# Layer start re-scheduled: parameter loads, the first row norm, and the mix rows moved ahead of the end of the memory projection

A Trainium2 kernel in raw Bass, reviewed for correctness before it was run.

## The reference

~~~python
import jax, jax.numpy as jnp
from jax import lax
import numpy as np
D_MODEL = 1024
BATCH = 1
SEQ = 256
DEPTH = 2
N_MEM = 256
EPS = 1e-6
NEG = -1e30
NSA_HEAD_DIM = 64
NSA_HEADS = (D_MODEL // 2) // NSA_HEAD_DIM
NSA_KV_GROUPS = 2
NSA_Q_WIDTH = NSA_HEADS * NSA_HEAD_DIM
NSA_KV_WIDTH = NSA_KV_GROUPS * NSA_HEAD_DIM
L_CMP = 32
D_CMP = 16
CMP_HIDDEN = 2 * NSA_HEAD_DIM
L_SLC = 64
N_SLC_SEL = 16
WINDOW = 512
Q_BLOCK = 128
FORCE_BONUS = 1.0e3
SGU_WIDTH = D_MODEL // 4
SGU_GROUPS = 4
SGU_CHUNK = 128
POOL_WIDTH = D_MODEL // 4
POOL_WINDOWS = (2, 4, 8, 16)
N_BRANCH = 3
IN_SPLITS = (NSA_Q_WIDTH, 6 * NSA_KV_WIDTH, 3 * NSA_HEADS, 2 * SGU_WIDTH, POOL_WIDTH, N_BRANCH * D_MODEL)
IN_WIDTH = NSA_Q_WIDTH + 6 * NSA_KV_WIDTH + 3 * NSA_HEADS + 2 * SGU_WIDTH + POOL_WIDTH + N_BRANCH * D_MODEL
XA_HEADS = 4
XA_HEAD_DIM = 128
XA_WIDTH = XA_HEADS * XA_HEAD_DIM
PEER_HEADS = 8
PEER_KEYS = 128
PEER_EXPERTS = PEER_KEYS * PEER_KEYS
PEER_QDIM = 128
PEER_TOPK = 16
PEER_BLOCK = 128
kernel_name = "hybrid_nsa_sgu_pool_peer_block"
def rms_norm(x, g):
    xf = x.astype(jnp.float32)
    y = xf * lax.rsqrt(jnp.mean(xf * xf, axis=-1, keepdims=True) + EPS)
    return (y * g).astype(x.dtype)
def layer_norm(x, g, b):
    xf = x.astype(jnp.float32)
    mu = jnp.mean(xf, axis=-1, keepdims=True)
    var = jnp.mean(jnp.square(xf - mu), axis=-1, keepdims=True)
    return ((xf - mu) * lax.rsqrt(var + EPS) * g + b).astype(x.dtype)
def masked_softmax(s, mask):
    s = jnp.where(mask, s.astype(jnp.float32), NEG)
    e = jnp.exp(s - jnp.max(s, axis=-1, keepdims=True)) * mask
    return e / jnp.maximum(jnp.sum(e, axis=-1, keepdims=True), 1e-30)
def nsa_attention(q, kv, gate_logits, q_norm, k_norm, cmp_pe, cmp_w1, cmp_w2):
    B, S, H, dk = q.shape
    G = NSA_KV_GROUPS
    R = H // G
    scale = dk ** -0.5
    q = rms_norm(q, q_norm)
    n_cmp = (S - L_CMP) // D_CMP + 1
    cmp_idx = np.arange(n_cmp)[:, None] * D_CMP + np.arange(L_CMP)[None, :]
    kv_raw = jnp.moveaxis(kv[:, :, 0:2], 2, 0)
    blocks = kv_raw[:, :, cmp_idx] + cmp_pe[:, None, None, :, None, :]
    hid = jax.nn.gelu(jnp.einsum('cbnlgd,clde->cbnge', blocks, cmp_w1))
    comp = jnp.einsum('cbnge,ced->cbngd', hid, cmp_w2)
    k_c = rms_norm(comp[0], k_norm[0])
    v_c = comp[1]
    cmp_end = jnp.asarray(np.arange(n_cmp) * D_CMP + L_CMP - 1)
    n_slc = S // L_SLC
    n_sel = min(N_SLC_SEL, n_slc)
    c0 = np.arange(n_cmp)[:, None] * D_CMP
    s0 = np.arange(n_slc)[None, :] * L_SLC
    overlap = np.minimum(c0 + L_CMP, s0 + L_SLC) - np.maximum(c0, s0)
    cmp_to_slc = jnp.asarray(np.maximum(overlap, 0) / D_CMP, dtype=jnp.float32)
    k_s = rms_norm(kv[:, :, 2], k_norm[1]).reshape(B, n_slc, L_SLC, G, dk).transpose(0, 3, 1, 2, 4)
    v_s = kv[:, :, 3].reshape(B, n_slc, L_SLC, G, dk).transpose(0, 3, 1, 2, 4)
    pad = ((0, 0), (WINDOW, 0), (0, 0), (0, 0))
    k_w = jnp.pad(rms_norm(kv[:, :, 4], k_norm[2]), pad)
    v_w = jnp.pad(kv[:, :, 5], pad)
    n_qb = S // Q_BLOCK
    q_blocks = q.reshape(B, n_qb, Q_BLOCK, G, R, dk).transpose(1, 0, 2, 3, 4, 5)
    g_blocks = jax.nn.sigmoid(gate_logits.astype(jnp.float32)).reshape(B, n_qb, Q_BLOCK, G, R, 3)
    g_blocks = g_blocks.transpose(1, 0, 2, 3, 4, 5)
    gather = jax.vmap(jax.vmap(lambda kb, i: kb[i]))
    def block(args):
        qb, qblk, gblk = args
        t = qb * Q_BLOCK + jnp.arange(Q_BLOCK)
        s = jnp.einsum('bqgrd,bngd->bgrqn', qblk, k_c) * scale
        p_c = masked_softmax(s, cmp_end[None, :] <= t[:, None])
        o_c = jnp.einsum('bgrqn,bngd->bqgrd', p_c.astype(v_c.dtype), v_c)
        imp = jnp.einsum('bgqn,nj->bgqj', jnp.sum(p_c, axis=2), cmp_to_slc)
        cur = t // L_SLC
        j = jnp.arange(n_slc)[None, :]
        forced = (j == 0) | (j == cur[:, None]) | (j == cur[:, None] - 1)
        sel_score = jnp.where(j <= cur[:, None], imp + FORCE_BONUS * forced, NEG)
        top_val, top_idx = lax.top_k(sel_score, n_sel)
        k_sel = gather(k_s, top_idx)
        v_sel = gather(v_s, top_idx)
        pos = top_idx[..., None] * L_SLC + jnp.arange(L_SLC)
        mask_s = (top_val[..., None] > 0.5 * NEG) & (pos <= t[:, None, None])
        s = jnp.einsum('bqgrd,bgqnld->bgrqnl', qblk, k_sel) * scale
        p_s = masked_softmax(s.reshape(B, G, R, Q_BLOCK, n_sel * L_SLC),
                             mask_s.reshape(B, G, 1, Q_BLOCK, n_sel * L_SLC)).reshape(s.shape)
        o_s = jnp.einsum('bgrqnl,bgqnld->bqgrd', p_s.astype(v_sel.dtype), v_sel)
        k_win = lax.dynamic_slice_in_dim(k_w, qb * Q_BLOCK, WINDOW + Q_BLOCK, axis=1)
        v_win = lax.dynamic_slice_in_dim(v_w, qb * Q_BLOCK, WINDOW + Q_BLOCK, axis=1)
        kpos = qb * Q_BLOCK - WINDOW + jnp.arange(WINDOW + Q_BLOCK)
        delta = t[:, None] - kpos[None, :]
        mask_w = (delta >= 0) & (delta < WINDOW) & (kpos[None, :] >= 0)
        s = jnp.einsum('bqgrd,bkgd->bgrqk', qblk, k_win) * scale
        p_w = masked_softmax(s, mask_w)
        o_w = jnp.einsum('bgrqk,bkgd->bqgrd', p_w.astype(v_win.dtype), v_win)
        o = (gblk[..., 0:1] * o_c + gblk[..., 1:2] * o_s + gblk[..., 2:3] * o_w)
        return o.astype(qblk.dtype)
    out = lax.map(block, (jnp.arange(n_qb), q_blocks, g_blocks))
    return out.transpose(1, 0, 2, 3, 4, 5).reshape(B, S, H * dk)
def spatial_gating(zg, ln_g, ln_b, w_s, b_s):
    B, S, _ = zg.shape
    zg = jax.nn.gelu(zg)
    u, v = jnp.split(zg, 2, axis=-1)
    v = layer_norm(v, ln_g, ln_b)
    n_ch = S // SGU_CHUNK
    v = v.reshape(B, n_ch, SGU_CHUNK, SGU_GROUPS, SGU_WIDTH // SGU_GROUPS)
    w = w_s * jnp.tril(jnp.ones((SGU_CHUNK, SGU_CHUNK), w_s.dtype))
    mixed = jnp.einsum('gts,bnsgc->bntgc', w, v) + b_s.T[:, :, None]
    return u * mixed.reshape(B, S, SGU_WIDTH)
def multiscale_pool(p, w_pool, scale):
    B, S, C = p.shape
    cg = C // len(POOL_WINDOWS)
    pf = p.astype(jnp.float32)
    csum = jnp.cumsum(pf, axis=1)
    csum_pad = jnp.pad(csum, ((0, 0), (1, 0), (0, 0)))
    pos = jnp.arange(S)
    outs = []
    for gi, w in enumerate(POOL_WINDOWS):
        sl = slice(gi * cg, (gi + 1) * cg)
        lower = jnp.pad(csum_pad[:, :S - w + 1, sl], ((0, 0), (w - 1, 0), (0, 0)))
        count = jnp.minimum(pos + 1, w).astype(jnp.float32)[None, :, None]
        outs.append((csum[:, :, sl] - lower) / count - pf[:, :, sl])
    d = jnp.stack(outs, axis=2)
    y = jnp.einsum('bsgc,gcd->bsgd', d, w_pool.astype(jnp.float32)).reshape(B, S, C) * scale
    return y.astype(p.dtype)
def memory_xattn(h, mem_h, wq, wk, wv, q_norm, k_norm, wo):
    B, S, _ = h.shape
    M = mem_h.shape[1]
    q = rms_norm((h @ wq).reshape(B, S, XA_HEADS, XA_HEAD_DIM), q_norm)
    k = rms_norm((mem_h @ wk).reshape(B, M, XA_HEADS, XA_HEAD_DIM), k_norm)
    v = (mem_h @ wv).reshape(B, M, XA_HEADS, XA_HEAD_DIM)
    s = jnp.einsum('bshd,bmhd->bhsm', q, k).astype(jnp.float32) * (XA_HEAD_DIM ** -0.5)
    p = jax.nn.softmax(s, axis=-1)
    o = jnp.einsum('bhsm,bmhd->bshd', p.astype(v.dtype), v).reshape(B, S, XA_WIDTH)
    return o @ wo
def peer_ffn(h, wq, keys1, keys2, u_tab, v_tab):
    B, S, D = h.shape
    half = PEER_QDIM // 2
    tokens = h.reshape(-1, PEER_BLOCK, D)
    def step(ht):
        T = ht.shape[0]
        q = (ht @ wq).reshape(T, PEER_HEADS, 2, half)
        s1 = jnp.einsum('thd,kd->thk', q[:, :, 0], keys1).astype(jnp.float32)
        s2 = jnp.einsum('thd,kd->thk', q[:, :, 1], keys2).astype(jnp.float32)
        v1, i1 = lax.top_k(s1, PEER_TOPK)
        v2, i2 = lax.top_k(s2, PEER_TOPK)
        cand = (v1[..., :, None] + v2[..., None, :]).reshape(T, PEER_HEADS, PEER_TOPK * PEER_TOPK)
        cv, ci = lax.top_k(cand, PEER_TOPK)
        a = jnp.take_along_axis(i1, ci // PEER_TOPK, axis=-1)
        b = jnp.take_along_axis(i2, ci % PEER_TOPK, axis=-1)
        e = a * PEER_KEYS + b
        g = jax.nn.softmax(cv, axis=-1)
        act = jax.nn.gelu(jnp.einsum('thkd,td->thk', u_tab[e], ht))
        return jnp.einsum('thk,thkd->td', (g * act).astype(ht.dtype), v_tab[e])
    return lax.map(step, tokens).reshape(B, S, D)
def setup_inputs(seed: int = 0) -> dict:
    key = jax.random.key(seed)
    ks = iter(jax.random.split(key, 40))
    f32 = jnp.float32
    L, D, dk = DEPTH, D_MODEL, NSA_HEAD_DIM
    cg = POOL_WIDTH // len(POOL_WINDOWS)
    def nrm(shape, scale):
        return jax.random.normal(next(ks), shape, f32) * scale
    def gain(shape):
        return 1.0 + 0.02 * jax.random.normal(next(ks), shape, f32)
    return {
        "x": nrm((BATCH, SEQ, D), 1.0),
        "mem": nrm((BATCH, N_MEM, D), 1.0),
        "mix_norm": gain((L, D)),
        "w_in": nrm((L, D, IN_WIDTH), D ** -0.5),
        "nsa_q_norm": gain((L, dk)),
        "nsa_k_norm": gain((L, 3, dk)),
        "cmp_pe": nrm((L, 2, L_CMP, dk), 0.5),
        "cmp_w1": nrm((L, 2, L_CMP, dk, CMP_HIDDEN), (L_CMP * dk) ** -0.5),
        "cmp_w2": nrm((L, 2, CMP_HIDDEN, dk), CMP_HIDDEN ** -0.5),
        "sgu_ln_g": gain((L, SGU_WIDTH)),
        "sgu_ln_b": nrm((L, SGU_WIDTH), 0.02),
        "sgu_w": nrm((L, SGU_GROUPS, SGU_CHUNK, SGU_CHUNK), SGU_CHUNK ** -0.5),
        "sgu_b": gain((L, SGU_GROUPS, SGU_CHUNK)),
        "pool_w": nrm((L, len(POOL_WINDOWS), cg, cg), cg ** -0.5),
        "pool_scale": gain((L, POOL_WIDTH)),
        "lift_a": nrm((L, NSA_Q_WIDTH, D), NSA_Q_WIDTH ** -0.5),
        "lift_b": nrm((L, SGU_WIDTH, D), SGU_WIDTH ** -0.5),
        "lift_c": nrm((L, POOL_WIDTH, D), POOL_WIDTH ** -0.5),
        "w_out": nrm((L, D, D), D ** -0.5),
        "xa_norm": gain((L, D)),
        "mem_norm": gain((L, D)),
        "xa_wq": nrm((L, D, XA_WIDTH), D ** -0.5),
        "xa_wk": nrm((L, D, XA_WIDTH), D ** -0.5),
        "xa_wv": nrm((L, D, XA_WIDTH), D ** -0.5),
        "xa_q_norm": gain((L, XA_HEAD_DIM)),
        "xa_k_norm": gain((L, XA_HEAD_DIM)),
        "xa_wo": nrm((L, XA_WIDTH, D), XA_WIDTH ** -0.5),
        "ffn_norm": gain((L, D)),
        "peer_wq": nrm((L, D, PEER_HEADS * PEER_QDIM), D ** -0.5),
        "peer_keys1": nrm((L, PEER_KEYS, PEER_QDIM // 2), (PEER_QDIM // 2) ** -0.5),
        "peer_keys2": nrm((L, PEER_KEYS, PEER_QDIM // 2), (PEER_QDIM // 2) ** -0.5),
        "peer_u": nrm((L, PEER_EXPERTS, D), D ** -0.5),
        "peer_v": nrm((L, PEER_EXPERTS, D), 0.25),
    }
def reference(x, mem, mix_norm, w_in, nsa_q_norm, nsa_k_norm, cmp_pe, cmp_w1, cmp_w2,
              sgu_ln_g, sgu_ln_b, sgu_w, sgu_b, pool_w, pool_scale, lift_a, lift_b, lift_c,
              w_out, xa_norm, mem_norm, xa_wq, xa_wk, xa_wv, xa_q_norm, xa_k_norm, xa_wo,
              ffn_norm, peer_wq, peer_keys1, peer_keys2, peer_u, peer_v):
    B, S, D = x.shape
    split_points = [int(c) for c in np.cumsum(IN_SPLITS)[:-1]]
    for l in range(DEPTH):
        h = rms_norm(x, mix_norm[l])
        z = h @ w_in[l]
        z_q, z_kv, z_g, z_sgu, z_pool, z_merge = jnp.split(z, split_points, axis=-1)
        o_a = nsa_attention(z_q.reshape(B, S, NSA_HEADS, NSA_HEAD_DIM),
                            z_kv.reshape(B, S, 6, NSA_KV_GROUPS, NSA_HEAD_DIM),
                            z_g.reshape(B, S, NSA_HEADS, 3),
                            nsa_q_norm[l], nsa_k_norm[l], cmp_pe[l], cmp_w1[l], cmp_w2[l])
        o_b = spatial_gating(z_sgu, sgu_ln_g[l], sgu_ln_b[l], sgu_w[l], sgu_b[l])
        o_c = multiscale_pool(z_pool, pool_w[l], pool_scale[l])
        gate = jax.nn.sigmoid(z_merge.astype(jnp.float32)).reshape(B, S, N_BRANCH, D).astype(x.dtype)
        merged = (gate[:, :, 0] * (o_a @ lift_a[l]) + gate[:, :, 1] * (o_b @ lift_b[l])
                  + gate[:, :, 2] * (o_c @ lift_c[l]))
        x = x + merged @ w_out[l]
        x = x + memory_xattn(rms_norm(x, xa_norm[l]), rms_norm(mem, mem_norm[l]),
                             xa_wq[l], xa_wk[l], xa_wv[l], xa_q_norm[l], xa_k_norm[l], xa_wo[l])
        x = x + peer_ffn(rms_norm(x, ffn_norm[l]), peer_wq[l], peer_keys1[l], peer_keys2[l],
                         peer_u[l], peer_v[l])
    return x
_drawn_inputs = setup_inputs
def setup_inputs(seed=0):
    import zlib
    import numpy as np
    out = dict(_drawn_inputs(seed))
    spreads = {}
    factors = {'nsa_q_norm': 7.905,
     'nsa_k_norm': 6.932,
     'sgu_ln_g': 4.647,
     'sgu_ln_b': 4.864,
     'sgu_b': 3.74,
     'pool_scale': 3.207,
     'xa_norm': 6.751,
     'mem_norm': 5.666,
     'xa_q_norm': 6.623,
     'xa_k_norm': 6.771,
     'ffn_norm': 3.818}
    for name, (base, spread) in spreads.items():
        noise = np.random.default_rng([zlib.crc32(name.encode()), seed]).standard_normal(out[name].shape)
        drawn = base * np.exp(spread * noise) if base else spread * noise
        out[name] = __import__('jax').numpy.asarray(drawn.astype(out[name].dtype))
    for name, factor in factors.items():
        out[name] = (out[name] * factor).astype(out[name].dtype)
    return out
~~~

## The kernel before

This version passed the check below.

Parts that the change does not touch are left out, as marked.

~~~python
from contextlib import ExitStack
import numpy as np
import concourse.bass as bass
from concourse import mybir
F32 = mybir.dt.float32
F32R = mybir.dt.float32r
BF16 = mybir.dt.bfloat16
U32 = mybir.dt.uint32
ALU = mybir.AluOpType
ACT = mybir.ActivationFunctionType
AX = mybir.AxisListType
P = 128
DEPTH, D, S, MEM = 2, 1024, 256, 256
EPS, NEG = 1e-6, -1e30
HEADS, DK, KVG = 8, 64, 2
PAIRS = HEADS // 2
L_CMP, D_CMP, CMP_HID = 32, 16, 128
N_CMP = (S - L_CMP) // D_CMP + 1
NP_ = 16
SGU_W, SGU_G, POOL_W = 256, 4, 256
WINDOWS = (2, 4, 8, 16)
XH, XD = 4, 128
PH, KEYS, TOPK = 8, 128, 16
T = S // P
KD = D // P
COL = 512
LOWEST = -3.0e38
PER_CHUNK = 2
SLOTS = 4
RAW = 4
HELD = RAW * PER_CHUNK
BLOCKS = (["mem_k", "mem_v", "z_q", "z_kv0", "z_kv1", "z_sgu"] + [f"z_m{i}" for i in range(6)]
          + ["lift_b0", "lift_c0", "lift_a0", "lift_b1", "lift_c1", "lift_a1"]
          + ["out0", "out1", "xq", "xo0", "xo1", "pq0", "pq1"])
DEPTH_OF = {"lift_a": 4, "lift_b": 2, "lift_c": 2, "xo": 4}
ROWS = dict(mem_k=("mem", 0), mem_v=("mem", 0), lift_a=("br", 0), lift_b=("br", 4), lift_c=("br", 6), out=("mg", 0),
            xq=("xa", 0), xo=("xo", 0), pq=("fu", 0))
SECOND = ("mg", "fu")
def pieces_of(block):
    return DEPTH_OF.get(block.rstrip("01"), KD)
ORDER = [(b, k) for b in BLOCKS for k in range(pieces_of(b))]
_at = ORDER.index(("out0", 0))
ORDER[_at:_at + 2 * KD] = [(b, 4 * half + k) for half in range(2) for b in ("out0", "out1") for k in range(4)]
PROJ = len(ORDER)
U_PIECES = V_PIECES = KEYS * 2
PIECES = PROJ + U_PIECES + V_PIECES
CHUNKS = PIECES // PER_CHUNK
LAST = {b: ORDER.index((b, pieces_of(b) - 1)) + 1 for b in BLOCKS}
SHARED = PROJ + U_PIECES + V_PIECES // 2
PARITY = {b: i % 2 for i, b in enumerate(BLOCKS)}
assert PROJ % HELD == 0
USES = [(f"mem_T{i}", i) for i in range(4)] + [(f"mix_T{i}", i) for i in range(4)]
USES += [("mk_T0", 0), ("mk_T1", 1), ("zg", 2), ("raw_T0", 0), ("raw_T1", 1), ("kn_T0", 2), ("kn_T1", 3),
         ("q_T0", 0), ("q_T1", 1), ("hid", 2), ("pool_d0", 0), ("pool_d1", 1), ("cmp_k", 2), ("cmp_v", 3),
         ("mixed", 0), ("pool_y", 1), ("kc_T", 2), ("cmp_s", 3)]
UNITS = [(t, br, j) for t in range(T) for br in range(2) for j in range(PAIRS)]
USES += [("s0", 0), ("s1", 1)]
for _u in range(len(UNITS)):
    USES += [(f"p_T{_u}", 2)]
    if _u + 2 < len(UNITS):
        USES += [(f"s{_u + 2}", _u % 2)]
    if _u % PAIRS == 0:
        USES += [(f"o{_u // PAIRS}", 3)]
    USES += {1: [("pc_T", 2)], 2: [("oc0", 2)], 3: [("oc1", 2)]}.get(_u, [])
USES += [("br_T2", 0), ("br_T0", 1), ("br_T1", 2)]
USES += [(f"mg_T{i}", (i + 3) % 4) for i in range(4)] + [(f"xa_T{i}", (i + 3) % 4) for i in range(4)]
USES += [("xq_T0", 0), ("xq_T1", 1)]
XUNITS = [(t, j) for t in range(T) for j in range(XH // 2)]
# ... lines 69 to 75 left out
USES += [("xo_T0", 0), ("xo_T1", 1)]
USES += [(f"{r}_T{i}", (i + 2) % 4) for r in ("fu", "ff") for i in range(4)]
USES += [(f"pq_T{i}", i) for i in range(4)]
USES += [(f"ps0_{i}", i) for i in range(4)] + [(f"ps1_{i}", i) for i in range(4)]
USES += [("slot_T0", 0), ("slot_T1", 1)]
G_TOK = 8
G_STEPS = S // G_TOK
HALF = KEYS // 2
LOAD_AT, NORM_AT, MEM_AT = HALF + 4, HALF + 12, (HALF + 20, HALF + 28, HALF + 36, HALF + 44)
PARTS = 3
EXP_AT, SLOTS_AT = 52, 56
assert 2 * G_STEPS == HALF
C_MIX, C_XA, C_FFN, C_MEM = 0, 8, 16, 24
C_QN, C_KN, C_XQN, C_XKN, C_PSC, C_SB, C_END = 32, 33, 36, 37, 38, 40, 44
K_ID, K_IO, K_CM, K_CN, K_C1, K_BM, K_I16 = 0, 128, 256, 512, 544, 576, 584
K_END = K_I16 + 16 + 1
OWN = [("memx", T * D), ("xn", T * D), ("mk", T * 512), ("mv", T * 512), ("mkT", XH * MEM), ("zkv", T * 768),
       ("zp", T * POOL_W), ("gates", T * 3072), ("ng", T * 24), ("knd", T * 512), ("KV2", 4 * S), ("blk", 2 * 16 * 32),
       ("w1", 4096), ("w2", 128), ("pe", 32), ("kTm", 2 * 4 * S), ("qT", PAIRS * S), ("ob", T * SGU_W),
       ("vn", T * SGU_W), ("sgw", 512), ("pw", 512), ("keys", 256), ("lnrow", 512), ("zgw", 192), ("tril", 128),
       ("pm", 1536), ("tmp", T * 512), ("cmp", 1024)]
REUSE = {"zq": ("memx", 0), "sg": ("memx", 1024), "rawd": ("mk", 0), "dT": ("mk", 0), "o": ("knd", 0),
         "junk": ("kTm", 0), "merged": ("w1", 0), "xo": ("gates", 4096), "pq": ("gates", 0), "pqT": ("gates", 2048),
         "sring": ("KV2", 0), "pT": ("blk", 0), "yT": ("vn", 0), "vblk": ("lnrow", 0),
         "rout": ("merged", 0), "topi": ("w1", 2048)}
OFF = {}
_o = 0
for _name, _size in OWN:
    OFF[_name] = _o
    _o += _size
for _name, (_first, _in) in REUSE.items():
    OFF[_name] = OFF[_first] + _in
assert min(OFF["rout"], OFF["topi"]) >= KEYS * S // 2
BIG = KEYS * S
assert _o <= BIG, _o
# ... lines 111 to 115 left out
def trunk(nc, x, mem, stream, cols, parb, parr, lnrow, zgw, consts, pm, tril, out):
    ctx = ExitStack()
    with ctx:
        def sb(name, shape, dt=F32):
            return ctx.enter_context(nc.sbuf_tensor(name, shape, dt))
        def sem(name):
            return ctx.enter_context(nc.semaphore(name))
# ... lines 123 to 125 left out
        X = sb("X", [P, T, D])
# ... lines 127 to 145 left out
        tblw = cst[:, K_END - 1:K_END]
        def region(name, size, *dims):
            v = big[:, OFF[name]:OFF[name] + size]
            if not dims:
# ... lines 150 to 233 left out
        acc = ctx.enter_context(nc.psum_tensor("acc", [P, 4, COL], F32))
        aux = ctx.enter_context(nc.psum_tensor("aux", [P, 4, COL], F32))
# ... lines 236 to 243 left out
        PER = dict(
# ... lines 245 to 260 left out
        PRIMED = dict(layer_free=2, u_out=4, g_out=2, acc_free0=1, acc_free1=1)
# ... lines 262 to 329 left out
        def _(sp):
            with sp.Fori(0, DEPTH * CHUNKS // RAW) as i:
                for r in range(RAW):
                    sp.wait_ge(lo_ready, i * (RAW * PER_CHUNK) + (r + 1) * PER_CHUNK)
                    sp.dma_start(raw[:, r], stream[bass.ds(i * RAW + r, 1)].rearrange(
                        "o p (k c) -> p (o k) c", c=COL)).then_inc(chunk_in[r], 16)
            sp.wait_ge(sig["layer_free"].sem, sig["layer_free"].value(DEPTH, 0))
            sp.dma_start(out.rearrange("(t p) d -> p t d", p=P), X[:]).then_inc(out_done, 16)
            sp.wait_ge(out_done, 16)
        @block.gpsimd
        def _(pool):
            pool.sem_inc(lo_ready, HELD)
            with pool.Fori(0, DEPTH) as layer:
                for first, end in ((0, SHARED), (SHARED, PIECES)):
                    with pool.Fori(0, (end - first) // HELD) as i:
                        for k in range(HELD):
# ... lines 346 to 352 left out
                            nc.gpsimd.tensor_tensor(w_lo[:, k % SLOTS, :], raw[:, k // PER_CHUNK, k % PER_CHUNK, :],
                                                    w_hi[:, k % SLOTS, :].bitcast(F32), ALU.subtract).then_inc(lo_ready, 1)
        @block.scalar
        def _(act):
            def load_memory(a, at):
                act.dma_start(memx, mem.rearrange("(t p) d -> p t d", p=P)).then_inc(sig["mem_in"].sem, 16)
                act.dma_start(col[:], cols[at].rearrange("o p c -> p (o c)")).then_inc(sig["mem_in"].sem, 16)
            def memory_hi(a, i):
                a.wait_filled(f"mem_T{i}")
                src = bank(f"mem_T{i}").rearrange("p (k t) -> p k t", t=S)
                for k in range(2):
                    kt = 2 * i + k
                    a.step(nc.scalar.activation(h_hi[:, kt, :], src[:, k, :], ACT.Copy,
                                                scale=col[:, C_MEM + kt:C_MEM + kt + 1]), "mem_hi" if k else None)
            first = Engine(act, 0, act_step)
            load_memory(first, slice(0, 1))
            act.dma_start(cst[:], consts).then_inc(const_in, 16)
            act.dma_start(X[:], x.rearrange("(t p) d -> p t d", p=P)).then_inc(x_in, 16)
            first.wait("mem_in")
            for t in range(T):
                nc.scalar.activation(junk[:, t, :], memx[:, t, :], ACT.Square, accum_out=ssm[:, t:t + 1]).then_inc(mem_sq, 1)
            act.wait_ge(mem_mean, 1)
            nc.scalar.activation(ssm, ssm, ACT.Sqrt).then_inc(mem_sqrt, 1)
            for i in range(4):
                memory_hi(first, i)
            act.sem_clear(act_step)
            forget(4, sig["mem_hi"])
            with act.Fori(0, DEPTH) as layer:
                a = Engine(act, layer, act_step)
                done = [0]
                PER_TURN = RAW * PER_CHUNK
                TURNS = CHUNKS // RAW * 16
                def hi_piece(k, turn_value, free_value):
                    act.wait_ge(chunk_in[(k // PER_CHUNK) % RAW], turn_value)
                    act.wait_ge(used, free_value)
                    nc.scalar.activation(w_hi[:, k % SLOTS, :], raw[:, (k // PER_CHUNK) % RAW, k % PER_CHUNK, :],
                                         ACT.Copy).then_inc(hi_ready, 1)
                def hi(n):
                    for _ in range(n):
                        k = done[0]
                        hi_piece(k, layer * TURNS + (k // PER_TURN + 1) * 16, layer * PIECES + (k + 1))
                        done[0] += 1
                        for m in range(5):
                            if done[0] == LAST[f"z_m{m}"] + SLOTS:
                                read_gates(m)
                def read_gates(m):
                    b = f"z_m{m}"
                    a.wait_pieces(LAST[b])
                    for t in range(T):
                        a.step(nc.scalar.activation(gates[:, t, m * COL:(m + 1) * COL], acc[:, PARITY[b] * 2 + t, :],
                                                    ACT.Tanh, scale=0.5), block=b if t == T - 1 else None)
                def hi_T(name, k0, nk, gain=1.0):
                    a.wait_filled(name)
                    src = bank(name).rearrange("p (k t) -> p k t", t=S)
                    for k in range(nk):
                        scale = gain if isinstance(gain, float) else col[:, gain + k:gain + k + 1]
                        a.step(nc.scalar.activation(rows_of(name[:2], k0)[0][:, k0 + k, :], src[:, k, :], ACT.Copy,
                                                    scale=scale), "hi_T" if k == nk - 1 else None)
                def half_squares(n):
                    for t in range(T):
                        a.step(nc.scalar.activation(junk[:, t, 0:COL], X[:, t, n * COL:(n + 1) * COL], ACT.Square,
                                                    accum_out=xsq[:, 2 * n + t:2 * n + t + 1]),
                               "x_sq" if n and t else None)
                def root(v, mean, done_name, k=1):
                    a.wait(mean, k)
                    a.step(nc.scalar.activation(v, v, ACT.Sqrt), done_name)
                hi(SLOTS)
                a.wait("layer_free", 0)
                for name, size, src in (("w1", 4256, parb), ("sgw", 1280, parr), ("zgw", 192, zgw)):
                    act.dma_start(big[:, OFF[name]:OFF[name] + size],
                                  src[bass.ds(layer, 1)].rearrange("o p c -> p (o c)")).then_inc(sig["params"].sem, 16)
                act.dma_start(lnr, lnrow[bass.ds(layer, 1)].broadcast_to((P, 512))).then_inc(sig["params"].sem, 16)
                act.dma_start(trl, tril).then_inc(sig["params"].sem, 16)
                act.dma_start(big[:, OFF["pm"]:OFF["pm"] + 1536], pm).then_inc(sig["params"].sem, 16)
                act.wait_ge(x_in, 16)
                for t in range(T):
                    a.step(nc.scalar.activation(junk[:, t, :], X[:, t, :], ACT.Square, accum_out=ssx[:, t:t + 1]),
                           "x_sq" if t else None)
                root(ssx, "x_mean", "x_sqrt", 1)
                hi(16)
                for i in range(4):
                    hi_T(f"mix_T{i}", 2 * i, 2, C_MIX + 2 * i)
                root(ssh[:, 0:8], "mk_mean", "mk_sqrt")
                hi(32)
                root(ssh, "qk_mean", "qk_sqrt")
                a.wait_pieces(LAST["z_sgu"])
                for t in range(T):
                    a.step(nc.scalar.activation(sg[:, t, :], acc[:, PARITY["z_sgu"] * 2 + t, :], ACT.Gelu_apprx_tanh),
                           block="z_sgu" if t == T - 1 else None)
                a.wait_filled("zg")
                a.step(nc.scalar.activation(ng, bank("zg")[:, 0:48].rearrange("p (t c) -> p t c", t=T), ACT.Tanh,
                                            scale=0.5),
                       drains="zg")
                hi(2)
                root(mvr[:, :, 1], "ln_mean", "ln_sqrt")
                hi(4)
                a.wait_filled("hid")
                a.step(nc.scalar.activation(hidT[:, :, :, 0:N_CMP], bank("hid")[:, 0:64].rearrange(
                    "p (c g n) -> p c g n", c=2, g=2)[:, :, :, 0:N_CMP], ACT.Gelu_apprx_tanh), drains="hid")
                hi(3)
                a.wait("kc_mean")
                a.step(nc.scalar.activation(ssk[0:32], ssk[0:32], ACT.Sqrt), "kc_sqrt")
                hi(7)
                a.wait("cs_ready")
                a.step(nc.scalar.activation(sc, sc, ACT.Exp), "cs_exp")
                for u, (t, br, j) in enumerate(UNITS):
                    w = P * (t + 1)
                    a.wait("s_ready", u + 1)
                    for h in range(2):
                        a.step(nc.scalar.activation(sring[:, u % 2, h, 0:w], sring[:, u % 2, h, 0:w], ACT.Exp,
                                                    bias=nmx[:, u % 2, h:h + 1],
                                                    accum_out=sums[:, (t * 2 + br) % 2, 2 * j + h:2 * j + h + 1]),
                               "p_exp" if h == 1 else None)
                    hi(2)
                hi_T("br_T2", 4, 2)
                for k in range(2):
                    a.step(nc.scalar.activation(h_hi[:, 6 + k, :], yT[:, k, :], ACT.Copy), "hi_T" if k else None)
                read_gates(5)
                hi(2)
                for i in range(2):
                    hi_T(f"br_T{i}", 2 * i, 2, 0.5)
                hi(10)
                for n in range(2):
                    for i in (2 * n, 2 * n + 1):
                        hi_T(f"mg_T{i}", 2 * i, 2, 0.5)
                    hi((8, 10)[n])
                for n in range(2):
                    for i in (2 * n, 2 * n + 1):
                        hi_T(f"xa_T{i}", 2 * i, 2, C_XA + 2 * i)
                    if n == 1:
                        hi(2)
                    a.wait_block(f"out{n}")
                    half_squares(n)
                    hi((3, 2)[n])
                root(ssx, "x_mean", "x_sqrt", 2)
                hi(3)
                root(ssh[:, 0:8], "xq_mean", "xq_sqrt")
                for u, (t, j) in enumerate(XUNITS):
# ... lines 491 to 496 left out
                for i in range(2):
                    hi_T(f"xo_T{i}", 2 * i, 2)
                hi(6)
                for n in range(2):
                    for i in (2 * n, 2 * n + 1):
                        hi_T(f"fu_T{i}", 2 * i, 2, C_FFN + 2 * i)
                    if n == 1:
                        hi(2)
                    a.wait_block(f"xo{n}")
                    half_squares(n)
                    hi((3, 2)[n])
                root(ssx, "x_mean", "x_sqrt", 3)
                for n in range(2):
                    hi((3, 8)[n])
                    for i in (2 * n, 2 * n + 1):
                        hi_T(f"ff_T{i}", 2 * i, 2, C_FFN + 2 * i)
# ... lines 513 to 516 left out
                def key_out(i, key):
                    act.wait_ge(used, layer * PIECES + i * 8 + (PROJ + SLOTS + 2 * (key + 1)))
                    nc.scalar.activation(key_rows(i, key), acc[:, key % 4, 0:S],
                                         ACT.Gelu_apprx_tanh).then_inc(sig["u_out"].sem, 1)
# ... lines 521 to 540 left out
                def key_hi(i, key):
                    act.wait_ge(used, layer * PIECES + i * 8 + (SLOTS + PROJ + U_PIECES + 2 * (key - 1)))
                    nc.scalar.activation(eg[:, key % 2, 0, :], key_rows(i, key), ACT.Copy).then_inc(sig["eg_hi"].sem, 1)
                a.wait("g_out", G_STEPS)
# ... lines 545 to 577 left out
                a.settle()
                act.sem_clear(act_step)
        @block.tensor
        def _(pe_):
# ... lines 582 to 596 left out
            with pe_.Fori(0, DEPTH) as layer:
# ... lines 598 to 618 left out
                def rows_there(tag, kt):
                    if (tag, kt // 2) not in waited:
                        waited.add((tag, kt // 2))
                        if (tag, kt) == ("br", 6):
                            e.wait("yrows_ready")
                        else:
                            e.wait_drained(f"{tag}_T{kt // 2}")
                def take(n):
                    for _ in range(n):
                        b, k, depth = piece_block[done[0]]
                        if k == 0:
                            i = BLOCKS.index(b)
                            s = sig[f"acc_free{i % 2}"]
                            pe_.wait_ge(s.sem, s.value(layer, i // 2))
                        pe_.wait_ge(lo_ready, layer * PIECES + (HELD + done[0] + 1))
                        slot = done[0] % SLOTS
                        tag, first = ROWS.get(b.rstrip("01"), ("mix", 0))
                        kt = first + k
                        rows_there(tag, kt)
                        r_hi, r_lo = rows_of(tag, kt)
                        for t in range(T):
                            dst = acc[:, PARITY[b] * 2 + t, :]
                            ts = slice(t * P, (t + 1) * P)
                            pe_.matmul(dst, r_hi[:, kt, ts], w_hi[:, slot, :], start=(k == 0), stop=False)
                            pe_.matmul(dst, r_hi[:, kt, ts], w_lo[:, slot, :], start=False, stop=False)
                            ins = pe_.matmul(dst, r_lo[:, kt, ts], w_hi[:, slot, :], start=False, stop=(k == depth - 1))
                        ins.then_inc(used, 1)
                        done[0] += 1
                for n in range(T):
                    e.wait("layer_free", n - 1)
                    take(8)
                e.wait("xn_ready", 1)
                rows_T([f"mix_T{i}" for i in range(4)], xn)
                take(16)
                e.wait("mk_n")
                for i in range(2):
                    transposes(f"mk_T{i}", [mk[:, t, h * XD:(h + 1) * XD] for h in (2 * i, 2 * i + 1) for t in range(T)])
                take(16)
                e.wait("zg_split")
                e.wait_bank_free("zg")
                for t in range(T):
                    for k in range(KD):
                        ts = slice(t * P, (t + 1) * P)
                        dst = bank("zg")[:, t * 24:(t + 1) * 24]
                        pe_.matmul(dst, h_hi[:, k, ts], zg_hi[:, k, :], start=(k == 0), stop=False)
                        pe_.matmul(dst, h_hi[:, k, ts], zg_lo[:, k, :], start=False, stop=False)
                        ins = pe_.matmul(dst, h_lo[:, k, ts], zg_hi[:, k, :], start=False, stop=(k == KD - 1))
                fill(ins, "zg")
                e.wait("rawd_ready")
                for i in range(2):
                    transposes(f"raw_T{i}", [rawd[:, t, cg, :, :] for cg in (2 * i, 2 * i + 1) for t in range(T)])
                e.wait("knd_ready")
                for br in range(2):
                    transposes(f"kn_T{br}", [knd[:, t, br, g, :, :] for g in range(KVG) for t in range(T)])
                take(3)
                e.wait("qn_ready")
                for i in range(2):
                    transposes(f"q_T{i}", [zq[:, t, j * P:(j + 1) * P] for j in (2 * i, 2 * i + 1) for t in range(T)])
                take(3)
                e.wait("params")
                e.wait("blk_ready")
                e.wait_bank_free("hid")
                for c in range(2):
                    for lp in range(L_CMP // 2):
                        ins = pe_.matmul(bank("hid")[:, c * 32:(c + 1) * 32], w1[:, c, lp, :],
                                         blk[:, c, lp, :, :], start=(lp == 0), stop=(lp == L_CMP // 2 - 1))
                fill(ins, "hid")
                for t in range(T):
# ... lines 687 to 694 left out
                    fill(ins, use)
                take(3)
                e.wait_drained("hid")
                e.wait_bank_free("cmp_k")
# ... lines 699 to 702 left out
                fill(pe_.matmul(bank("cmp_v")[:, 0:DK], hid_rep, w2[:, 1, :], start=True, stop=True), "cmp_v")
                take(3)
                e.wait("sgw_ready")
                e.wait("vn_ready")
                e.wait_bank_free("mixed")
                for t in range(T):
                    for g in range(SGU_G):
                        at = t * SGU_W + g * 64
                        ins = pe_.matmul(bank("mixed")[:, at:at + 64], sgw[:, g, :], vn[:, t, g * 64:(g + 1) * 64],
                                         start=True, stop=True)
                fill(ins, "mixed")
# ... lines 714 to 721 left out
                fill(ins, "pool_y")
                take(2)
                e.wait("kcd_ready")
                e.wait_bank_free("kc_T")
# ... lines 726 to 797 left out
                e.wait_drained("xq_T1")
                e.wait_block("mem_v")
                xscores(0)
                xscores(1)
# ... lines 802 to 909 left out
        def _(dve):
            V = nc.vector
            V.memset(zeros[:], 0.0).then_inc(zero_set, 1)
            dve.wait_ge(const_in, 16)
            V.tensor_copy(iota_b[:], iota).then_inc(zero_set, 1)
            V.tensor_copy(ranks[:, :, :, :], iota16.unsqueeze(1).unsqueeze(3).broadcast_to((P, 2, TOPK, PH))).then_inc(zero_set, 1)
            dve.wait_ge(zero_set, 3)
            for n, v in PRIMED.items():
                if n != "layer_free":
                    dve.sem_inc(sig[n].sem, v)
            for d in drained:
                dve.sem_inc(d.sem, 1)
            dve.sem_inc(sig["layer_free"].sem, PRIMED["layer_free"])
            def memory_rows(d):
                d.wait("mem_in")
# ... lines 925 to 927 left out
            def memory_lo(d, i):
                d.wait("mem_hi", i + 1)
                src = bank(f"mem_T{i}").rearrange("p (k t) -> p k t", t=S)
                for k in range(2):
                    kt = 2 * i + k
                    ins = V.scalar_tensor_tensor(out=h_lo[:, kt, :], in0=src[:, k, :], scalar=col[:, C_MEM + kt:C_MEM + kt + 1],
                                                 in1=h_hi[:, kt, :].bitcast(F32), op0=ALU.mult, op1=ALU.subtract)
                    if k:
                        d.step(ins, drains=f"mem_T{i}")
# ... lines 937 to 948 left out
            forget(1, sig["mem_n"], *drained)
            dve.wait_ge(x_in, 16)
            with dve.Fori(0, DEPTH) as layer:
                d = Engine(dve, layer, dve_step)
                hiT = [0]
                def stt(o, i0, s, i1, op0, op1):
                    return V.scalar_tensor_tensor(out=o, in0=i0, scalar=s, in1=i1, op0=op0, op1=op1)
                def lo_T(name, k0, nk, gain=1.0, src=None):
                    hiT[0] += 1
                    d.wait("hi_T", hiT[0])
                    r_hi, r_lo = rows_of(name[:2], k0)
                    if src is None:
                        src = bank(name).rearrange("p (k t) -> p k t", t=S)
                    for k in range(nk):
                        dst, hi = r_lo[:, k0 + k, :], r_hi[:, k0 + k, :].bitcast(F32)
                        g = gain if isinstance(gain, float) else col[:, gain + k:gain + k + 1]
                        ins = stt(dst, src[:, k, :], g, hi, ALU.mult, ALU.subtract)
                        if k < nk - 1:
                            d.step(ins)
                        elif name in turn:
                            d.step(ins, drains=name)
                        else:
                            d.step(ins, name)
                def mean(v, n, name):
                    d.step(V.tensor_scalar(v, v, 1.0 / n, EPS, ALU.mult, ALU.add), name)
                def rows_norm(v, src, dst, name):
                    for t in range(T):
                        d.step(V.tensor_scalar(dst[:, t, :], src[:, t, :], v[:, t:t + 1], None, ALU.mult),
                               name if t == T - 1 else None)
                def read_block(b, dsts, scale=None):
                    d.wait_pieces(LAST[b])
                    n = len(dsts)
                    for i, (t, c0, c1, dst) in enumerate(dsts):
                        src = acc[:, PARITY[b] * 2 + t, c0:c1]
                        ins = V.tensor_copy(dst, src) if scale is None else \
                            V.tensor_scalar(dst, src, scale[:, t:t + 1], None, ALU.mult)
                        d.step(ins, block=b if i == n - 1 else None)
                d.wait("x_sq", 1)
                mean(ssx, D, "x_mean")
                d.wait("x_sqrt", 1)
                d.step(V.reciprocal(ssx, ssx))
                rows_norm(ssx, X, xn, "xn_ready")
                d.wait("params")
                zgf = zg_hi[:, :, :].bitcast(F32)
                d.step(V.tensor_copy(zg_hi[:, :, :], zgr))
                d.step(V.tensor_tensor(zg_lo[:, :, :], zgr, zgf, ALU.subtract), "zg_split")
                for br in range(2):
                    for h in range(2):
                        d.step(V.memset(kTm[(1 - h) * DK:(2 - h) * DK, br, :, h, :], 0.0))
                d.step(V.memset(hid_rep, 0.0))
                d.step(V.memset(hidT, 0.0))
                d.step(V.memset(KcB, 0.0))
                d.step(V.memset(blk, 0.0))
                d.step(V.tensor_tensor(sgw, sgw, trl.unsqueeze(1).broadcast_to((P, SGU_G, P)), ALU.mult), "sgw_ready")
                read_block("mem_k", [(t, 0, COL, mk[:, t, :]) for t in range(T)])
                read_block("mem_v", [(t, 0, COL, mv[:, t, :]) for t in range(T)])
                for i in range(4):
                    lo_T(f"mix_T{i}", 2 * i, 2, C_MIX + 2 * i)
                mkh = mk.rearrange("p t (h c) -> p (t h) c", c=XD)
                tmph = tmp.rearrange("p t (h c) -> p (t h) c", c=XD)
                d.step(V.tensor_tensor(tmph, mkh, mkh, ALU.mult))
                d.step(V.tensor_reduce(ssh[:, 0:8], tmph, AX.X, ALU.add))
                mean(ssh[:, 0:8], XD, "mk_mean")
                d.wait("mk_sqrt")
                d.step(V.reciprocal(ssh[:, 0:8], ssh[:, 0:8]))
                d.step(V.tensor_tensor(mkh, mkh, ssh[:, 0:8].unsqueeze(2).broadcast_to((P, 8, XD)), ALU.mult), "mk_n")
                zkf = zkv.rearrange("p t c d -> p t (c d)")
                read_block("z_q", [(t, 0, COL, zq[:, t, :]) for t in range(T)])
                read_block("z_kv0", [(t, 0, COL, zkf[:, t, 0:COL]) for t in range(T)])
                for i in range(2):
                    d.wait_filled(f"mk_T{i}")
                    d.step(V.tensor_scalar(mkT[:, 2 * i:2 * i + 2, :], bank(f"mk_T{i}").rearrange("p (h m) -> p h m", h=2),
                                           col[:, C_XKN:C_XKN + 1], None, ALU.mult), drains=f"mk_T{i}")
                read_block("z_kv1", [(t, 0, 256, zkf[:, t, COL:768]) for t in range(T)]
                           + [(t, 256, COL, zp[:, t, :]) for t in range(T)])
                for t in range(T):
                    src = zkv[:, t, 0:2, :].rearrange("p c (g d) -> p (c g) d", g=2).unsqueeze(2).broadcast_to((P, 4, 2, DK))
                    d.step(V.tensor_copy(rawd[:, t], src), "rawd_ready" if t else None)
                zqh = zq.rearrange("p t (h c) -> p (t h) c", c=DK)
                tq = tmp.rearrange("p t (h c) -> p (t h) c", c=DK)
                d.step(V.tensor_tensor(tq, zqh, zqh, ALU.mult))
                d.step(V.tensor_reduce(ssh[:, 0:16], tq, AX.X, ALU.add))
                for br in range(2):
                    kk = zkv[:, :, 2 + 2 * br, :].rearrange("p t (g c) -> p t g c", g=2)
                    tk = tmp[:, 0, 0:256].rearrange("p (t g c) -> p t g c", t=2, g=2)
                    d.step(V.tensor_tensor(tk, kk, kk, ALU.mult))
                    d.step(V.tensor_reduce(ssh[:, 16 + 4 * br:20 + 4 * br].rearrange("p (t g) -> p t g", t=2), tk,
                                           AX.X, ALU.add))
                mean(ssh, DK, "qk_mean")
                d.wait("qk_sqrt")
                d.step(V.reciprocal(ssh, ssh))
                for t in range(T):
                    for br in range(2):
                        r = ssh[:, 16 + 4 * br + 2 * t:18 + 4 * br + 2 * t].unsqueeze(2).unsqueeze(3).broadcast_to((P, 2, 2, DK))
                        src = zkv[:, t, 2 + 2 * br, :].rearrange("p (g c) -> p g c", g=2).unsqueeze(2).broadcast_to((P, 2, 2, DK))
                        d.step(V.tensor_tensor(knd[:, t, br], src, r, ALU.mult), "knd_ready" if t and br else None)
                d.step(V.tensor_tensor(zqh, zqh, ssh[:, 0:16].unsqueeze(2).broadcast_to((P, 16, DK)), ALU.mult), "qn_ready")
                d.wait_block("z_sgu")
                for t in range(T):
# ... lines 1048 to 1057 left out
                for c in range(2):
                    for lh in range(2):
                        for g in range(KVG):
                            src = k2[:, :, 2 * c + g, lh:lh + N_CMP, 0]
                            add = pe[:, c, 8 * lh:8 * lh + 8].unsqueeze(2).broadcast_to((P, 8, N_CMP))
                            d.step(V.tensor_tensor(blk[:, c, 8 * lh:8 * lh + 8, g, 0:N_CMP], src, add, ALU.add),
                                   "blk_ready" if c and lh and g else None)
# ... lines 1065 to 1082 left out
                for t in range(T):
                    d.step(V.tensor_scalar(vn[:, t, :], sg[:, t, SGU_W:2 * SGU_W], mvr[:, t, 0:1], mvr[:, t, 1:2],
                                           ALU.subtract, ALU.mult))
                    d.step(V.tensor_tensor(vn[:, t, :], vn[:, t, :], lnr[:, 0:256], ALU.mult))
                    d.step(V.tensor_tensor(vn[:, t, :], vn[:, t, :], lnr[:, 256:512], ALU.add), "vn_ready" if t else None)
                d.wait_drained("hid")
                d.step(V.tensor_copy(hid_rep[:, :, :, 0:N_CMP],
                                     hidT[:, 1, :, 0:N_CMP].unsqueeze(2).broadcast_to((P, 2, 4, N_CMP))), "hidrep")
                for t in range(T):
                    use = f"pool_d{t}"
# ... lines 1093 to 1365 left out
                def weighted(i, q):
                    src = experts[:, bass.ds(i * 4 + q, 1), :].rearrange("p o t -> p (o t)")
                    dve.wait_ge(sig["eg_hi"].sem, layer * KEYS + i * 4 + (q + 1))
                    V.tensor_tensor(eg[:, q % 2, 1, :], src, eg[:, q % 2, 0, :].bitcast(F32),
                                    ALU.subtract).then_inc(sig["eg_ready"].sem, 1)
                hot_rows(0, 0, 0)
                hot_weights(0, 0, 0)
# ... lines 1373 to 1411 left out
                for k0, k1 in zip((HALF, NORM_AT) + lo_at, (NORM_AT,) + lo_at + (KEYS,)):
# ... lines 1413 to 1419 left out
                    with dve.Fori(k0 // 4, k1 // 4) as i:
# ... lines 1421 to 1424 left out
                        V.tensor_tensor(w_lo[:, SLOTS - 1, :], raw[:, RAW - 1, PER_CHUNK - 1, :],
                                        w_hi[:, SLOTS - 1, :].bitcast(F32), ALU.subtract).then_inc(lo_shared, 1)
                d.wait("eg_ready")
                d.wait("v_out")
# ... lines 1429 to 1460 left out
def layouts(inp):
# ... lines 1462 to 1486 left out
    cols[:DEPTH, :, C_QN] = np.tile(inp["nsa_q_norm"], (1, 2))
    cols[:DEPTH, :, C_KN:C_KN + 3] = np.tile(inp["nsa_k_norm"], (1, 1, 2)).transpose(0, 2, 1)
# ... lines 1489 to 1508 left out
_INS = ["x", "mem", "stream", "cols", "parb", "parr", "lnrow", "zgw", "consts", "pm", "tril"]
def kernel(**inputs):
# ... lines 1511 to 1514 left out
    aps = {k: nc.dram_tensor(k + "_dram", arrays[k].shape, mybir.dt.float32, kind="ExternalInput").ap() for k in _INS}
    out = nc.dram_tensor("out_dram", (S, D), mybir.dt.float32, kind="ExternalOutput").ap()
# ... lines 1517 to 1520 left out
~~~

## The change

The start of each layer is shortened by overlapping it with the memory projection. The first norm's squares start as soon as each token tile of X is free, and parameter loads are spread between weight splits. The tensor engine transposes the normalised rows after 11 pieces instead of 16. To let the first mix rows be written while `mem_v` still reads the memory rows, "mix" joins the tags that use the second row buffer. The later mix rows wait for pieces 14 and 16, and the vector engine's parameter work moves behind the `mk` norm.

~~~diff
--- before.py
+++ after.py
@@ -34,9 +34,9 @@
           + ["out0", "out1", "xq", "xo0", "xo1", "pq0", "pq1"])
 DEPTH_OF = {"lift_a": 4, "lift_b": 2, "lift_c": 2, "xo": 4}
 ROWS = dict(mem_k=("mem", 0), mem_v=("mem", 0), lift_a=("br", 0), lift_b=("br", 4), lift_c=("br", 6), out=("mg", 0),
             xq=("xa", 0), xo=("xo", 0), pq=("fu", 0))
-SECOND = ("mg", "fu")
+SECOND = ("mix", "mg", "fu")
 def pieces_of(block):
     return DEPTH_OF.get(block.rstrip("01"), KD)
 ORDER = [(b, k) for b in BLOCKS for k in range(pieces_of(b))]
 _at = ORDER.index(("out0", 0))
@@ -416,25 +416,38 @@
                 def root(v, mean, done_name, k=1):
                     a.wait(mean, k)
                     a.step(nc.scalar.activation(v, v, ACT.Sqrt), done_name)
                 hi(SLOTS)
-                a.wait("layer_free", 0)
-                for name, size, src in (("w1", 4256, parb), ("sgw", 1280, parr), ("zgw", 192, zgw)):
-                    act.dma_start(big[:, OFF[name]:OFF[name] + size],
-                                  src[bass.ds(layer, 1)].rearrange("o p c -> p (o c)")).then_inc(sig["params"].sem, 16)
-                act.dma_start(lnr, lnrow[bass.ds(layer, 1)].broadcast_to((P, 512))).then_inc(sig["params"].sem, 16)
-                act.dma_start(trl, tril).then_inc(sig["params"].sem, 16)
-                act.dma_start(big[:, OFF["pm"]:OFF["pm"] + 1536], pm).then_inc(sig["params"].sem, 16)
-                act.wait_ge(x_in, 16)
-                for t in range(T):
+                for t in range(T):
+                    a.wait("layer_free", t - 1)
+                    if t == 0:
+                        act.wait_ge(x_in, 16)
                     a.step(nc.scalar.activation(junk[:, t, :], X[:, t, :], ACT.Square, accum_out=ssx[:, t:t + 1]),
                            "x_sq" if t else None)
+                hi(2)
                 root(ssx, "x_mean", "x_sqrt", 1)
-                hi(16)
-                for i in range(4):
+                hi(1)
+                params = sig["params"].sem
+                for name, size, src in (("zgw", 192, zgw), ("w1", 4256, parb), ("sgw", 1280, parr)):
+                    act.dma_start(big[:, OFF[name]:OFF[name] + size],
+                                  src[bass.ds(layer, 1)].rearrange("o p c -> p (o c)")).then_inc(params, 16)
+                    hi(1)
+                act.dma_start(lnr, lnrow[bass.ds(layer, 1)].broadcast_to((P, 512))).then_inc(params, 16)
+                hi(1)
+                act.dma_start(trl, tril).then_inc(params, 16)
+                hi(1)
+                act.dma_start(big[:, OFF["pm"]:OFF["pm"] + 1536], pm).then_inc(params, 16)
+                hi(2)
+                for i in range(2):
                     hi_T(f"mix_T{i}", 2 * i, 2, C_MIX + 2 * i)
+                hi(3)
+                a.wait_pieces(14)
+                hi_T("mix_T2", 4, 2, C_MIX + 4)
+                a.wait_pieces(16)
+                hi_T("mix_T3", 6, 2, C_MIX + 6)
+                hi(6)
                 root(ssh[:, 0:8], "mk_mean", "mk_sqrt")
-                hi(32)
+                hi(29)
                 root(ssh, "qk_mean", "qk_sqrt")
                 a.wait_pieces(LAST["z_sgu"])
                 for t in range(T):
                     a.step(nc.scalar.activation(sg[:, t, :], acc[:, PARITY["z_sgu"] * 2 + t, :], ACT.Gelu_apprx_tanh),
@@ -645,12 +658,12 @@
                         ins.then_inc(used, 1)
                         done[0] += 1
                 for n in range(T):
                     e.wait("layer_free", n - 1)
-                    take(8)
+                    take((8, 3)[n])
                 e.wait("xn_ready", 1)
                 rows_T([f"mix_T{i}" for i in range(4)], xn)
-                take(16)
+                take(21)
                 e.wait("mk_n")
                 for i in range(2):
                     transposes(f"mk_T{i}", [mk[:, t, h * XD:(h + 1) * XD] for h in (2 * i, 2 * i + 1) for t in range(T)])
                 take(16)
@@ -987,32 +1000,34 @@
                 mean(ssx, D, "x_mean")
                 d.wait("x_sqrt", 1)
                 d.step(V.reciprocal(ssx, ssx))
                 rows_norm(ssx, X, xn, "xn_ready")
-                d.wait("params")
-                zgf = zg_hi[:, :, :].bitcast(F32)
-                d.step(V.tensor_copy(zg_hi[:, :, :], zgr))
-                d.step(V.tensor_tensor(zg_lo[:, :, :], zgr, zgf, ALU.subtract), "zg_split")
                 for br in range(2):
                     for h in range(2):
                         d.step(V.memset(kTm[(1 - h) * DK:(2 - h) * DK, br, :, h, :], 0.0))
                 d.step(V.memset(hid_rep, 0.0))
                 d.step(V.memset(hidT, 0.0))
                 d.step(V.memset(KcB, 0.0))
                 d.step(V.memset(blk, 0.0))
-                d.step(V.tensor_tensor(sgw, sgw, trl.unsqueeze(1).broadcast_to((P, SGU_G, P)), ALU.mult), "sgw_ready")
                 read_block("mem_k", [(t, 0, COL, mk[:, t, :]) for t in range(T)])
-                read_block("mem_v", [(t, 0, COL, mv[:, t, :]) for t in range(T)])
-                for i in range(4):
+                for i in range(2):
                     lo_T(f"mix_T{i}", 2 * i, 2, C_MIX + 2 * i)
                 mkh = mk.rearrange("p t (h c) -> p (t h) c", c=XD)
                 tmph = tmp.rearrange("p t (h c) -> p (t h) c", c=XD)
                 d.step(V.tensor_tensor(tmph, mkh, mkh, ALU.mult))
                 d.step(V.tensor_reduce(ssh[:, 0:8], tmph, AX.X, ALU.add))
                 mean(ssh[:, 0:8], XD, "mk_mean")
+                for i in (2, 3):
+                    lo_T(f"mix_T{i}", 2 * i, 2, C_MIX + 2 * i)
+                read_block("mem_v", [(t, 0, COL, mv[:, t, :]) for t in range(T)])
                 d.wait("mk_sqrt")
                 d.step(V.reciprocal(ssh[:, 0:8], ssh[:, 0:8]))
                 d.step(V.tensor_tensor(mkh, mkh, ssh[:, 0:8].unsqueeze(2).broadcast_to((P, 8, XD)), ALU.mult), "mk_n")
+                d.wait("params")
+                zgf = zg_hi[:, :, :].bitcast(F32)
+                d.step(V.tensor_copy(zg_hi[:, :, :], zgr))
+                d.step(V.tensor_tensor(zg_lo[:, :, :], zgr, zgf, ALU.subtract), "zg_split")
+                d.step(V.tensor_tensor(sgw, sgw, trl.unsqueeze(1).broadcast_to((P, SGU_G, P)), ALU.mult), "sgw_ready")
                 zkf = zkv.rearrange("p t c d -> p t (c d)")
                 read_block("z_q", [(t, 0, COL, zq[:, t, :]) for t in range(T)])
                 read_block("z_kv0", [(t, 0, COL, zkf[:, t, 0:COL]) for t in range(T)])
                 for i in range(2):
~~~

## The check

The check is the build for the chip, then a run in the instruction-level simulator with its race detector on. The run must end, and the outputs must be finite and agree with the reference within bounds. The ways it can end:

A. it passes
B. a data race: two accesses to the same memory (SBUF, PSUM or DRAM) that nothing orders, a PSUM bank conflict among them
C. a semaphore race: a wait that different increments can meet, or an increment or clear that is not ordered with a wait and can change what the wait sees
D. deadlock or hang: instructions wait on each other for ever, whether the build finds the cycle, the simulator stops, or the run times out
E. NaN or inf turns up in an output or on the way
F. wrong values: finite, but they differ from the reference by more than the check allows
G. a read of memory that was never written or still holds another tile's data, or an access out of bounds
H. the build refuses the kernel: no space, an operand or instruction that the hardware rules do not allow, or a check of the builder such as low-precision accumulation
I. the chip stops the program with an error

## The review, before the run

**Row buffers (least trust).** `rows_of` is not shown, but its use is clear. Tags in `SECOND` keep rows 0..3 in a second buffer and rows 4..7 in `h_hi`/`h_lo`. The `out0`/`out1` order in halves of four fits this, and so do the new `a.wait_pieces(14)` and `a.wait_pieces(16)`. Piece 8+kt of `mem_v` reads row kt, so rows 4,5 are free after 14 pieces and rows 6,7 after 16. Rows 0..3 get no such wait, so they must live in the second buffer.

The reader asks with the full tag: `ROWS.get(b.rstrip("01"), ("mix", 0))`, then `rows_of(tag, kt)`. Both writers ask with two letters: `rows_of(name[:2], k0)` in `hi_T` and in `lo_T`. For `mix_T0` that is "mi", which is not in `("mix", "mg", "fu")`. "mg" and "fu" were two letters long, so the truncation never mattered before. With a plain membership test, ACT and DVE still write mix rows 0..3 into `h_hi`/`h_lo`.

**Order on row 3.**
- PE takes 8+3 = 11 pieces (0..10), transposes all four mix banks, then takes piece 11, which is `mem_v` kt=3 and reads `h_hi[:, 3]` and `h_lo[:, 3]`.
- ACT has done 4+2+1+3+1+1+2 = 14 splits before `hi_T("mix_T1")`. Piece 13's split waits for `used` ≥ 14. With the four slots primed, that means only 10 pieces taken.
- `wait_filled("mix_T1")` proves only the 11 pieces ahead of the transposes. Row 2 (piece 10) is covered; row 3 (piece 11) is not.
- ACT's write of `h_hi[:, 3]` and DVE's write of `h_lo[:, 3]` are therefore unordered with PE's reads for piece 11.
- Before the change, 20 splits meant 16 pieces taken, and PE's transposes also came after piece 15.

Afterwards PE would read rows 0..3 of "mix" in the second buffer, which in layer 0 nothing shown has written. That comes at piece 16. Its split follows ACT's `mix_T1` write, so the race comes first.

**If `rows_of` does map "mi" to the second buffer.** The gate-logit matmuls still read `h_hi[:, k, ts]` and `h_lo[:, k, ts]` for all eight k. Rows 0..3 would then be memory rows, giving finite but wrong NSA gates. No consistent reading makes both places right.

**Checked and found safe.**
- Split counts: the old 4+16+32 = 52 equals the new 4+2+1+3+1+1+2+3+6+29 = 52. PE: 8+3+21 = 32, as before.
- No deadlock. `wait_pieces(16)` needs splits 0..15, and 17 are done. The following `hi(6)` reaches piece 22, which needs 19 taken. Pieces 16..18 need mix T0 and T1 drained and `mem_k` read, and DVE does both before it waits for the third `hi_T`.
- `mk_mean` is signalled before DVE needs `mk_sqrt`. ACT reaches that root after `hi(6)`, so there is no cycle with `mem_v`.
- `layer_free` with t-1 matches PE's own waits, and each X tile is read after its own increment. The DMAs follow the t=1 wait, so they still come after both.
- `params` still receives six increments of 16. `zg_split` and `sgw_ready` stay behind `d.wait("params")`.
- The memsets of `kTm`, `hidT`, `KcB` and `blk` no longer wait for `params`. None is a DMA target, and `junk` (aliasing `kTm`) is finished by `x_sq`.
- `hi_T` order T0..T3 agrees with DVE's `hiT` counter. Bank order is unchanged.
- No shape or dtype changes.

Chances: A 4%, B 62%, C 2%, D 3%, E 6%, F 15%, G 7%, H 1%, I 0%.
Forecast: B.

## The result

The version failed with a data race.

~~~text
RaceCondition: Single-core race (core 0)
WRITE(h_hi) without proper synchronization with prior op READ(h_hi) which is PE instruction #100, but this WRITE is only synchronized with PE instructions through #90.
Prior Instruction I-2987 :  PE Matmult out=[dt.float32@acc_set+1024:[[2048, 128], [1, 512]]] in=[dt.float32r@w_lo_set+1536:[[2048, 128], [1, 512]], dt.float32r@h_hi_set+768:[[2048, 128], [1, 128]]] start_tensor_calc=False stop_tensor_calc=False tile_size=(128, 128) tile_position=(0, 0) 
Current Instruction I-399 : ACT Activation wait:S[act_step]>=3 out=[dt.float32r@h_hi_set+768:[[2048, 128], [1, 256]]] in=[dt.float32@aux_set+768:[[2048, 128], [1, 256]], 0, dt.float32@col_set+3:[[44, 128], [1, 1]], 0] func=ActivationFunctionType.Copy  update:S[hi_T]++1
~~~

## The repair

A later version passed the same check. Against the failing version:

~~~diff
--- before.py
+++ after.py
@@ -29,19 +29,19 @@
 SLOTS = 4
 RAW = 4
 HELD = RAW * PER_CHUNK
 BLOCKS = (["mem_k", "mem_v", "z_q", "z_kv0", "z_kv1", "z_sgu"] + [f"z_m{i}" for i in range(6)]
           + ["lift_b0", "lift_c0", "lift_a0", "lift_b1", "lift_c1", "lift_a1"]
           + ["out0", "out1", "xq", "xo0", "xo1", "pq0", "pq1"])
 DEPTH_OF = {"lift_a": 4, "lift_b": 2, "lift_c": 2, "xo": 4}
 ROWS = dict(mem_k=("mem", 0), mem_v=("mem", 0), lift_a=("br", 0), lift_b=("br", 4), lift_c=("br", 6), out=("mg", 0),
             xq=("xa", 0), xo=("xo", 0), pq=("fu", 0))
-SECOND = ("mix", "mg", "fu")
+SECOND = ("mi", "mix", "mg", "fu")
 def pieces_of(block):
     return DEPTH_OF.get(block.rstrip("01"), KD)
 ORDER = [(b, k) for b in BLOCKS for k in range(pieces_of(b))]
 _at = ORDER.index(("out0", 0))
 ORDER[_at:_at + 2 * KD] = [(b, 4 * half + k) for half in range(2) for b in ("out0", "out1") for k in range(4)]
 PROJ = len(ORDER)
 U_PIECES = V_PIECES = KEYS * 2
 PIECES = PROJ + U_PIECES + V_PIECES
 CHUNKS = PIECES // PER_CHUNK
@@ -667,21 +667,22 @@
                 for i in range(2):
                     transposes(f"mk_T{i}", [mk[:, t, h * XD:(h + 1) * XD] for h in (2 * i, 2 * i + 1) for t in range(T)])
                 take(16)
                 e.wait("zg_split")
                 e.wait_bank_free("zg")
                 for t in range(T):
                     for k in range(KD):
                         ts = slice(t * P, (t + 1) * P)
                         dst = bank("zg")[:, t * 24:(t + 1) * 24]
-                        pe_.matmul(dst, h_hi[:, k, ts], zg_hi[:, k, :], start=(k == 0), stop=False)
-                        pe_.matmul(dst, h_hi[:, k, ts], zg_lo[:, k, :], start=False, stop=False)
-                        ins = pe_.matmul(dst, h_lo[:, k, ts], zg_hi[:, k, :], start=False, stop=(k == KD - 1))
+                        r_hi, r_lo = rows_of("mix", k)
+                        pe_.matmul(dst, r_hi[:, k, ts], zg_hi[:, k, :], start=(k == 0), stop=False)
+                        pe_.matmul(dst, r_hi[:, k, ts], zg_lo[:, k, :], start=False, stop=False)
+                        ins = pe_.matmul(dst, r_lo[:, k, ts], zg_hi[:, k, :], start=False, stop=(k == KD - 1))
                 fill(ins, "zg")
                 e.wait("rawd_ready")
                 for i in range(2):
                     transposes(f"raw_T{i}", [rawd[:, t, cg, :, :] for cg in (2 * i, 2 * i + 1) for t in range(T)])
                 e.wait("knd_ready")
                 for br in range(2):
                     transposes(f"kn_T{br}", [knd[:, t, br, g, :, :] for g in range(KVG) for t in range(T)])
                 take(3)
                 e.wait("qn_ready")
~~~

## Which parts matter

Each of these was run through the same check:

- only the part of the repair at lines 38 to 38 (from `SECOND = ("mix", "mg", "fu")`) of the failing version: gave wrong values ("output 0 (1, 256, 1024): relative error 7.883e-01 (under 2e-2 is asked for); farthest at (0, 219, 641): -12.96383285522461 for 33.3294792175293")
- only the part of the repair at lines 676 to 678 (from `pe_.matmul(dst, h_hi[:, k, ts], zg_hi[:, k, :], start=(k == 0), stop=F`) of the failing version: failed with a data race, as before

## Why

**The fault.** The change added the tag "mix" to the list of tags kept in the second row buffer: `SECOND = ("mix", "mg", "fu")`. The readers and writers of those rows do not use the same key.

- PE's reader takes the full tag, `ROWS.get(b.rstrip("01"), ("mix", 0))`, then `rows_of(tag, kt)`.
- ACT's `hi_T` writes through `rows_of(name[:2], k0)`, and so does DVE's `lo_T`. For `mix_T1` the key is "mi".

"mg" and "fu" are two letters long, so cutting them changes nothing. "mi" is not in the tuple, so mix rows 0..3 were still written to `h_hi` and `h_lo`, where the memory rows lie. The body of `rows_of` is left out, but the message shows the ACT write landing in `h_hi`.

As scheduled, the mix write of row 3 had to go elsewhere to be safe, and the second buffer was meant to take rows 0..3. Earlier, PE took 16 pieces before the mix transposes, so a filled mix bank proved that every `mem_v` read was over. Now `take((8, 3)[n])` stops at 11 pieces (0..10). `mem_v` rows 3..7 are read after the transposes. ACT waits for pieces 14 and 16 only before `mix_T2` and `mix_T3`.

**The message, decoded.**

- The write is at `h_hi_set+768`, and 768 = 3 × 256, so it is row 3. Its source `aux_set+768` is the second half of bank 1 and its gain is `col_set+3`. This is `hi_T("mix_T1")` with k = 1.
- The prior read is of row 3 with `w_lo_set+1536` (slot 3) into `acc_set+1024` (bank 2). This is the second matmul of piece 11, `mem_v` kt = 3, t = 0.

The numbers agree if the left-out memory transposes are 16. Those 16, plus 11 pieces of 6 matmuls (66) and the 8 transposes of `mix_T0` and `mix_T1`, make 90. That is the "through #90" which `wait_filled("mix_T1")` proves. Eight more transposes make 98, so piece 11 starts at #99 and its `w_lo` matmul is #100. This is the first trip over layers.

Rows 0..2 were safe from this race, because pieces 8..10 come before #90. DVE's write of `h_lo` row 3 has the same gap by reading; no message shows it.

**The repair.** Two parts are needed, as the runs of parts show.

1. `SECOND = ("mi", "mix", "mg", "fu")` makes writers and the piece reader name the same buffer. This removes the race by moving the write off the memory rows, so it cures the race and does not hide it.
2. The gate-logit matmuls named `h_hi` and `h_lo` directly for all eight k. They agreed with the writers only while the writers missed the second buffer. With line 38 alone, k = 0..3 read rows that are not the mix rows, and the run gave a relative error of 7.883e-01. `r_hi, r_lo = rows_of("mix", k)` corrects that.

The second part alone left the race as before, because it moves no write.

**Not settled.** The failing version would also have had PE read mix rows 0..3 for `z_q` from a buffer that ACT had not written with them. The race stopped the run first, so that outcome was not run. The evidence does not show which data the gate matmuls read in the second layer with line 38 alone. The moved parameter loads and DVE work needed no repair: the repaired version keeps them and passes.

## On a chip

Yes, harm is possible: by the code, nothing holds ACT's write of row 3 until PE has read it for piece 11, so part of `mem_v` could be computed from mix rows, depending on timing. The Trainium skill's architecture overview says that the engines run in parallel and are ordered only through semaphores. No chip run is shown.

## The review in hindsight

The review chose B and named the cause. The deciding step was to compare the two keys: "For `mix_T0` that is "mi", which is not in `("mix", "mg", "fu")`." It then counted which pieces PE has taken when `mix_T1` is filled, and found that "Row 2 (piece 10) is covered; row 3 (piece 11) is not." The tool's message is that access: offset 768 is row 3, read by piece 11 and written by the `mix_T1` copy.

It marked `rows_of` as not shown and worked out the other reading too. Its forecast that the gate matmuls would then give "finite but wrong NSA gates" fits the run with only line 38 repaired. It also ranked the race ahead of the wrong-buffer read at piece 16, which matches the first failure. No real flaw was found in the argument.

## What to carry to other kernels

When a buffer is chosen by a tag, compare the exact key at every reader and writer, shortened forms such as `name[:2]` included; a new tag of another length can split them. When rows move to another buffer, also search for code that names the old buffer directly. When a producer is moved earlier, count which reads of the old contents its wait still proves finished, row by row. Here each of the two places had to be repaired: one alone still raced, the other alone gave wrong values.
